# A change to a kernel

A Trainium2 kernel in raw Bass. Each change is traced through the code before it is run; then its result is given, and at the end why.

## The inputs

From the reference program:

~~~python
D_MODEL = 1024
BATCH = 1
SEQ = 1024
DEPTH = 1
MEM_LEN = 256
C_CONV = D_MODEL
CONV_WIDTH = 31
SB_HEADS = 16
SB_HEAD_DIM = D_MODEL // SB_HEADS
D_ATT = SB_HEADS * SB_HEAD_DIM
N_BRANCHES = 2
D_IN = 2 * C_CONV + 3 * D_ATT + N_BRANCHES * D_MODEL
Q_BLOCK = 128
XA_HEADS = 4
XA_HEAD_DIM = D_MODEL // XA_HEADS
PEER_HEADS = 8
PEER_KEYS = 128
PEER_EXPERTS = PEER_KEYS * PEER_KEYS
PEER_QDIM = 256
PEER_HALF = PEER_QDIM // 2
PEER_TOPK = 16
TOK_BLOCK = 128
EPS = 1e-6
kernel_name = "hybrid_conv_stickbreak_peer_block"
_drawn_inputs = setup_inputs
def setup_inputs(seed: int = 0) -> dict:
    key = jax.random.key(seed)
    ks = jax.random.split(key, 26)
    def nrm(k, shape, scale):
        return jax.random.normal(k, shape, jnp.float32) * scale
    def gain(k, shape):
        return 1.0 + 0.01 * jax.random.normal(k, shape, jnp.float32)
    L = DEPTH
    return {
        "x": nrm(ks[0], (BATCH, SEQ, D_MODEL), 1.0),
        "mem": nrm(ks[1], (BATCH, MEM_LEN, D_MODEL), 1.0),
        "norm_mix_g": gain(ks[2], (L, D_MODEL)),
        "w_in": nrm(ks[3], (L, D_MODEL, D_IN), D_MODEL ** -0.5),
        "b_gate": nrm(ks[4], (L, N_BRANCHES * D_MODEL), 0.1),
        "conv_dw_w": nrm(ks[5], (L, CONV_WIDTH, C_CONV), CONV_WIDTH ** -0.5),
        "conv_dw_b": nrm(ks[6], (L, C_CONV), 0.02),
        "conv_ln_g": gain(ks[7], (L, C_CONV)),
        "conv_ln_b": nrm(ks[8], (L, C_CONV), 0.02),
        "w_conv_out": nrm(ks[9], (L, C_CONV, D_MODEL), C_CONV ** -0.5),
        "w_attn_out": nrm(ks[10], (L, D_ATT, D_MODEL), D_ATT ** -0.5),
        "w_out": nrm(ks[11], (L, D_MODEL, D_MODEL), D_MODEL ** -0.5),
        "norm_xattn_g": gain(ks[12], (L, D_MODEL)),
        "norm_mem_g": gain(ks[13], (L, D_MODEL)),
        "w_xq": nrm(ks[14], (L, D_MODEL, D_MODEL), D_MODEL ** -0.5),
        "w_xkv": nrm(ks[15], (L, D_MODEL, 2 * D_MODEL), D_MODEL ** -0.5),
        "w_xo": nrm(ks[16], (L, D_MODEL, D_MODEL), D_MODEL ** -0.5),
        "norm_ffn_g": gain(ks[17], (L, D_MODEL)),
        "w_peer_q": nrm(ks[18], (L, D_MODEL, PEER_HEADS * PEER_QDIM), D_MODEL ** -0.5),
        "peer_sub_keys": nrm(ks[19], (L, 2, PEER_KEYS, PEER_HALF), PEER_HALF ** -0.5),
        "peer_u": nrm(ks[20], (L, PEER_EXPERTS, D_MODEL), D_MODEL ** -0.5),
        "peer_v": nrm(ks[21], (L, PEER_EXPERTS, D_MODEL), PEER_HEADS ** -0.5),
        "norm_final_g": gain(ks[22], (D_MODEL,)),
    }
def setup_inputs(seed=0):
    import zlib
    import numpy as np
    out = dict(_drawn_inputs(seed))
    spreads = {}
    factors = {'norm_mix_g': 4.025,
     'conv_ln_g': 5.307,
     'conv_ln_b': 3.843,
     'norm_xattn_g': 8.0,
     'norm_mem_g': 8.0,
     'norm_ffn_g': 26.352,
     'norm_final_g': 31.792}
    for name, (base, spread) in spreads.items():
        noise = np.random.default_rng([zlib.crc32(name.encode()), seed]).standard_normal(out[name].shape)
        drawn = base * np.exp(spread * noise) if base else spread * noise
        out[name] = __import__('jax').numpy.asarray(drawn.astype(out[name].dtype))
    for name, factor in factors.items():
        out[name] = (out[name] * factor).astype(out[name].dtype)
    return out
~~~

## The kernel

This version passes the check below. Parts that the changes do not touch are left out, as marked.

~~~python
from contextlib import ExitStack
import numpy as np
import concourse.bass as bass
from concourse import mybir
P = 128
D = 1024
T = 1024
M = 256
NC = D // P
NT = T // P
H = 512
TAPS = 31
# ... lines 13 to 20 left out
KEYS = 128
# ... lines 22 to 32 left out
ds = bass.ds
class Phase:
    def __init__(self, nc, tag):
        self.nc, self.tag, self.tensors, self.sems = nc, tag, ExitStack(), []
    def __enter__(self):
        return self
    def sb(self, name, shape, dt=F32):
        return self.tensors.enter_context(self.nc.sbuf_tensor(f"{self.tag}_{name}", shape, dt))
    def at(self, name, shape, dt, offset):
        return self.nc.alloc_sbuf_tensor_at(f"{self.tag}_{name}", shape, dt, offset=offset)
    def ps(self, name, shape):
        return self.tensors.enter_context(self.nc.psum_tensor(f"{self.tag}_{name}", shape, F32))
    def sem(self, name, start=0):
        self.sems.append(self.nc.alloc_semaphore(name=f"{self.tag}_{name}"))
        if start:
            self.nc.gpsimd.sem_inc(self.sems[-1], start)
        return self.sems[-1]
# ... lines 50 to 57 left out
class Rsqrt:
    def __init__(self, m, name, n, room=None):
        self.mean, self.inv, self.rstd = room or [m.sb(f"{name}_{what}", [P, n])[:] for what in ("mean", "inv", "rstd")]
        self.step = m.sem(f"{name}_step")
        self.logged = m.sem(f"{name}_logged")
        self.rooted = m.sem(f"{name}_rooted")
        self.made = m.sem(f"{name}_made")
    def start(self, nc, dve, sums, psum_free):
        for i, (cols, src) in enumerate(sums):
            nc.vector.tensor_scalar(self.mean[:, cols], src, 1.0 / D, EPS, ALU.mult, ALU.add).then_inc(psum_free(i), 1)
        for i in range(len(sums)):
            dve.wait_ge(psum_free(i), 1)
        dve.sem_inc(self.step, 1)
    def root(self, nc, act):
        act.wait_ge(self.step, 1)
        nc.scalar.activation(self.rstd, self.mean, ACT.Ln).then_inc(self.logged, 1)
        act.wait_ge(self.logged, 1)
        nc.scalar.activation(self.rstd, self.rstd, ACT.Exp, scale=-0.5).then_inc(self.rooted, 1)
    def finish(self, nc, dve):
        dve.wait_ge(self.rooted, 1)
        nc.vector.scalar_tensor_tensor(out=self.inv, in0=self.rstd, scalar=-0.5, in1=self.rstd,
                                       op0=ALU.mult, op1=ALU.mult).then_inc(self.step, 1)
        dve.wait_ge(self.step, 2)
        nc.vector.tensor_tensor(self.inv, self.inv, self.mean, ALU.mult).then_inc(self.step, 1)
        dve.wait_ge(self.step, 3)
        nc.vector.scalar_tensor_tensor(out=self.rstd, in0=self.inv, scalar=1.5, in1=self.rstd,
                                       op0=ALU.add, op1=ALU.mult).then_inc(self.made, 1)
class SumSquares:
    def __init__(self, m, sq, total, out):
        self.sq, self.total, self.out = sq, total, out
        self.made, self.added, self.done = m.sem("sq_made"), m.sem("sq_added"), m.sem("sq_summed")
    def square(self, nc, act, k, x):
        if k >= 3:
            act.wait_ge(self.added, k - 1)
        dst = self.sq[:, k % 2] if k else self.total
        nc.scalar.activation(dst, x, ACT.Square).then_inc(self.made, 1)
    def add(self, nc, dve, k):
        dve.wait_ge(self.made, k + 1)
        if k == 0:
            dve.sem_inc(self.added, 1)
            return
        dve.wait_ge(self.added, k)
        nc.vector.tensor_tensor(self.total, self.total, self.sq[:, k % 2], ALU.add).then_inc(self.added, 1)
    def sum(self, nc, pe, ones):
        pe.wait_ge(self.added, NC)
        for h in range(2):
            mm = nc.tensor.matmul(self.out[:, h], ones, self.total[:, h * H:h * H + H], start=True, stop=True)
        mm.then_inc(self.done, 1)
def three_pass(nc, out, terms, first=True, last=True):
    for i, (whi, wlo, xhi, xlo) in enumerate(terms):
        nc.tensor.matmul(out, whi, xhi, start=(first and i == 0), stop=False)
        nc.tensor.matmul(out, whi, xlo, start=False, stop=False)
        mm = nc.tensor.matmul(out, wlo, xhi, start=False, stop=(last and i == len(terms) - 1))
    return mm
# ... lines 112 to 118 left out
    def load(self, sync, stream, n, slot, first=False):
        if not first:
            sync.wait_ge(self.lo_made, n - 1)
        sync.dma_start(self.raw[:, slot], stream[ds(n, 1)].rearrange("a p c n -> (a p) c n")).then_inc(self.loaded[slot], 16)
    def split_high(self, act, n, half, slot):
        act.wait_ge(self.loaded[slot], half * 16 + 16)
        self.nc.scalar.activation(self.hi[:, slot], self.raw[:, slot], ACT.Copy).then_inc(self.hi_made, 1)
    def split_low(self, pool, n, slot):
        pool.wait_ge(self.hi_made, n + 1)
        self.nc.gpsimd.tensor_tensor(self.lo[:, slot], self.raw[:, slot], self.hi[:, slot].bitcast(F32), ALU.subtract
                                     ).then_inc(self.lo_made, 1)
# ... lines 130 to 132 left out
def mixer_phase(nc, xT, gain, wstream, conv_w, y_out, attn_out, gate_out):
    with Phase(nc, "mix") as m:
# ... lines 135 to 138 left out
        NB = NG // 2
# ... lines 140 to 149 left out
        sq = oT
        g_sb = m.sb("gain", [P, NC])
        ones = m.sb("ones", [P, P])
# ... lines 153 to 168 left out
        norm = Rsqrt(m, "norm", T, [b[:].rearrange("p s h -> p (s h)") for b in (ls, lw, wt)])
        gemm = m.ps("gemm", [P, 2, H])
        zps = m.ps("z", [P, 2, H])
        cps = m.ps("c", [P, 2, H])
        ops = m.ps("o", [P, 2, H])
        x_loaded = [m.sem(f"x_loaded{i}") for i in range(4)]
        c_loaded = m.sem("c_loaded")
        const_made = m.sem("const_made")
        squares = SumSquares(m, sq, norm.inv, gemm)
        h_made = m.sem("h_made")
        hhi_made, hlo_made = m.sem("hhi_made"), m.sem("hlo_made")
        group_done = m.sem("group_done")
# ... lines 181 to 231 left out
        TAPS_AT = [(0, 2)] + [(1, 2)] * 9 + [(1, 1), (0, 0)]
# ... lines 233 to 558 left out
def merge_phase(nc, xT, y_in, attn_in, gate_in, wstream, ln_g, ln_b, gate_b, half_out, x_out):
    with Phase(nc, "merge") as m:
        xy = m.sb("xy", [P, NC, T])
        ahi, alo = m.sb("ahi", [P, NC, T], F32R), m.sb("alo", [P, NC, T], F32R)
# ... lines 563 to 567 left out
        norm = Rsqrt(m, "norm", T, (mean[:], part[:, 0], part[:, 1]))
        sq = m.sb("sq", [P, H])
        ones = m.sb("ones", [P, P])
# ... lines 571 to 580 left out
        sq_made, sq_added, var_sum = m.sem("sq_made"), m.sem("sq_added"), m.sem("var_sum")
        sums_read = [m.sem(f"sums_read{h}") for h in range(2)]
        scaled, z_made, zhi_made, zlo_made = m.sem("scaled"), m.sem("z_made"), m.sem("zhi_made"), m.sem("zlo_made")
        group_done = m.sem("group_done")
        bank_read = m.sem("bank_read", start=4)
# ... lines 586 to 591 left out
        x_loaded, x_stored = m.sem("x_loaded"), m.sem("x_stored")
# ... lines 593 to 647 left out
        def _(pe):
            def chunk(n, s, xhi, xlo, made=None):
                w.ready(pe, n)
                for h in range(2):
                    pe.wait_ge(bank_read, n * 2 + (h + 1))
                    hs = slice(h * H, h * H + H)
# ... lines 654 to 679 left out
        def _(act):
# ... lines 681 to 696 left out
            def squares(g0, g1):
# ... lines 698 to 727 left out
        def _(dve):
# ... lines 729 to 748 left out
            def add_squares(g0, g1):
                for g in range(g0, g1):
                    hs = slice((g % 2) * H, (g % 2) * H + H)
# ... lines 752 to 790 left out
            dve.wait_ge(x_loaded, 16)
            def output(n, i, s):
                for h in range(2):
                    x = flat(xy[:, ds(n - 2 * NC, 1), h * H:h * H + H])
# ... lines 795 to 814 stand in the diff
        ones = m.sb("ones", [P, P])
# ... lines 816 to 821 left out
        inv = m.sb("inv", [P, 2, NT])
        prob = m.sb("prob", [P, 2, 2, M])
        pT = m.sb("pT", [P, MT, T])
        gemm = m.ps("gemm", [P, 2, H])
# ... lines 826 to 828 left out
        x_loaded = [m.sem(f"x_loaded{i}") for i in range(2)]
# ... lines 830 to 832 left out
        sq_made, sq_added, sum_done = m.sem("sq_made"), m.sem("sq_added"), m.sem("sum_done")
        sum_read = [m.sem(f"sum_read{h}") for h in range(2)]
        h_made, hhi_made, hlo_made = m.sem("h_made"), m.sem("hhi_made"), m.sem("hlo_made")
        group_done = m.sem("group_done")
        bank_read = m.sem("bank_read", start=2)
        v_turned, v_made = m.sem("v_turned"), m.sem("v_made")
        score_done, top_made, exp_made = m.sem("score_done"), m.sem("top_made"), m.sem("exp_made")
        inv_made, prob_made = m.sem("inv_made"), m.sem("prob_made")
# ... lines 841 to 846 stand in the diff
            return n if n < KV else KV + 2 * (n - KV) + h
        @block.sync
        def _(sync):
            sync.dma_start(mem[:], memT).then_inc(m_loaded, 16)
            for s in range(2):
                w.load(sync, wstream, s, s, first=True)
            sync.dma_start(g_sb[:], gain).then_inc(c_loaded, 16)
            sync.dma_start(mg_sb[:], mem_gain).then_inc(c_loaded, 16)
            for i in range(2):
                sync.dma_start(xq[:, 4 * i:4 * i + 4], x_in[:, 4 * i:4 * i + 4]).then_inc(x_loaded[i], 16)
            def weights(i0, i1):
                with sync.Fori(i0, i1) as i:
                    for s in range(2):
                        w.load(sync, wstream, i * 2 + s, s)
            weights(1, 3 * NC // 2 + 2)
# ... lines 862 to 871 stand in the diff
            pool.wait_ge(made, 1)
            nc.gpsimd.affine_select(out=ident[:], in_=ones[:], pattern=[[-1, P]], compare_op=ALU.is_equal, fill=0.0,
                                    base=0, channel_multiplier=1).then_inc(made, 1)
            with pool.Fori(0, 2 * NC) as i:
# ... lines 876 to 878 left out
        def _(pe):
# ... lines 880 to 908 left out
            def project(n, slot, made=None):
                w.ready(pe, n)
                for h in range(2):
                    pe.wait_ge(bank_read, n * 2 + (h + 1 - KV))
                    hs = slice(h * H, h * H + H)
# ... lines 914 to 968 left out
        def _(act):
# ... lines 970 to 975 left out
            for k in range(NC):
                act.wait_ge(mh_made, k + 1)
                nc.scalar.activation(mhi[:, k], mem[:, k], ACT.Copy).then_inc(mhi_made, 1)
# ... lines 979 to 985 stand in the diff
                nc.scalar.activation(sq[:, k % 2], xq[:, k], ACT.Square).then_inc(sq_made, 1)
            for n in range(KV):
                act.wait_ge(group_done, n + 1)
                if n < NC:
                    nc.scalar.activation(kT[:, n], gemm[:, n % 2, 0:M], ACT.Copy).then_inc(bank_read, 1)
# ... lines 991 to 1023 left out
            for u in range(STEPS + 2):
# ... lines 1025 to 1033 left out
                        nc.scalar.activation(prob[:, s % 2, x], score[:, s % 2, x], ACT.Exp, bias=top[:, hd % 2, t:t + 1],
                                             accum_out=total[:, hd % 2, t:t + 1]).then_inc(exp_made, 1)
# ... lines 1036 to 1045 stand in the diff
            mnorm.start(nc, dve, [(slice(0, M), out[:, 0, 0:M])], lambda h: msum_read)
            mnorm.finish(nc, dve)
# ... lines 1048 to 1052 left out
            for k in range(NC):
                dve.wait_ge(mhi_made, k + 1)
                nc.vector.tensor_tensor(mlo[:, k], mem[:, k], mhi[:, k].bitcast(F32), ALU.subtract).then_inc(mlo_made, 1)
            dve.wait_ge(sq_made, 1)
            dve.sem_inc(sq_added, 1)
# ... lines 1058 to 1064 stand in the diff
            dve.wait_ge(norm.made, 1)
            def values(k):
# ... lines 1067 to 1073 stand in the diff
                    values(k)
                dve.wait_ge(hhi_made, k + 1)
                nc.vector.tensor_tensor(hlo[:, k], xq[:, k], hhi[:, k].bitcast(F32), ALU.subtract).then_inc(hlo_made, 1)
# ... lines 1077 to 1087 left out
            def outputs_low(hd):
                for g in range(2 * HC):
                    dve.wait_ge(ohi_made, 2 * HC * hd + g + 1)
                    k, hs = hd * HC + g // 2, slice(g % 2 * H, g % 2 * H + H)
                    nc.vector.tensor_tensor(hlo[:, k, hs], out[:, g % 2], hhi[:, k, hs].bitcast(F32), ALU.subtract
                                            ).then_inc(olo_made, 1)
            for u in range(STEPS + 1):
# ... lines 1095 to 1100 left out
                    normalise(u - 1)
                if u >= S + 2 and u % S == 2:
# ... lines 1103 to 1115 stand in the diff
        self.nc, self.out, self.pairs_in = nc, out, pairs_in
        self.h_hi, self.h_lo = h_hi, h_lo
        self.t_hi, self.t_lo = m.sb("t_hi", [P, 3, 4, H], F32R), m.sb("t_lo", [P, 3, 4, H], F32R)
        at = (nc.sbuf_base + 31) // 32 * 32
# ... lines 1120 to 1124 left out
        self.ps = m.ps("products", [P, 4, H])
# ... lines 1126 to 1128 left out
        self.done = m.sem("product_done")
        self.copied = m.sem("p1_copied")
        self.added = m.sem("product_added")
        self.freed = [m.sem(f"c_freed{c}", start=1) for c in range(4)]
        self.gelu = m.sem("gelu_made")
    def block(self, c):
        return self.out[:, c // 2, c % 2 * H:c % 2 * H + H]
    def load(self, sync, n):
        if n >= 2:
            sync.wait_ge(self.done, self.NP * (n - 2) + 5)
        sync.dma_start(self.raw[:, n % 2].rearrange("p b n -> p (b n)"),
                       self.pairs_in[n].rearrange("p a c n -> p (a c n)")).then_inc(self.loaded[n % 2], 16)
# ... lines 1141 to 1177 left out
    def product(self, pe, n, s, j, made=None):
        first = isinstance(n, int) and n == 0
        if j != 1:
            group = (0, None, 1, 2, 2, 3, 3)[j]
# ... lines 1182 to 1209 left out
    def add(self, dve, n, j):
        tt, c, ps, count = self.nc.vector.tensor_tensor, self.block, self.ps, n * self.NP
        dve.wait_ge(self.done, count + (j + 1))
        if j == 2:
            dve.wait_ge(self.copied, n + 1)
            dve.wait_ge(self.freed[1], n * 16 + 1)
            tt(c(1), c(0), ps[:, 2], ALU.add).then_inc(self.added, 1)
            dve.wait_ge(self.added, count + 1)
            tt(c(0), c(0), ps[:, 1], ALU.add).then_inc(self.added, 1)
        elif j == 3:
            dve.wait_ge(self.freed[3], n * 16 + 1)
            dve.wait_ge(self.added, count + 1)
            tt(c(3), c(1), ps[:, 3], ALU.add).then_inc(self.added, 1)
        elif j == 4:
            dve.wait_ge(self.freed[2], n * 16 + 1)
            dve.wait_ge(self.added, count + 3)
            tt(c(2), c(3), ps[:, 0], ALU.subtract).then_inc(self.added, 1)
        elif j == 5:
            tt(c(1), c(1), ps[:, 1], ALU.add).then_inc(self.added, 1)
            dve.wait_ge(self.added, count + 4)
            tt(c(3), c(3), ps[:, 1], ALU.add).then_inc(self.added, 1)
        else:
            dve.wait_ge(self.added, count + 5)
            tt(c(1), c(1), ps[:, 2], ALU.add).then_inc(self.added, 1)
def pair_kinds():
    kinds = [0]
    for hd in range(PH):
# ... lines 1237 to 1243 stand in the diff
        N = len(KINDS)
        xT = front[:, 0:8192].rearrange("p (c t) -> p c t", c=NC)
        sc = front[:, 0:2048].rearrange("p (c t n) -> p c t n", c=2, t=NT)
        sc2 = front[:, 2048:4096].rearrange("p (c t n) -> p c t n", c=2, t=NT)
        cand = front[:, 2048:4096].rearrange("p (t n) -> p t n", t=NT)
        cand2 = front[:, 4096:6144].rearrange("p (t n) -> p t n", t=NT)
        hit = front[:, 4096:6144].rearrange("p (t a b) -> p t a b", t=NT, a=K)
        res = front[:, 6144:9216].rearrange("p (r t h k) -> p r t h k", r=3, t=NT, h=PH)
        out = front[:, 9216:11264].rearrange("p (a t) -> p a t", a=2)
# ... lines 1253 to 1259 stand in the diff
        top = m.sb("top", [P, 2, NT, K])
# ... lines 1261 to 1268 left out
        expv = m.sb("expv", [P, NT, K])
# ... lines 1270 to 1279 stand in the diff
        t_made, thi_made, tlo_made = m.sem("t_made"), m.sem("thi_made"), m.sem("tlo_made")
# ... lines 1281 to 1306 left out
        def pair_of(hd, i):
# ... lines 1308 to 1317 stand in the diff
            sync.dma_start(h12, B12).then_inc(h12_stored, 16)
            u = 0
            for n, kind in enumerate(KINDS):
                def store(c):
                    sync.wait_ge(pr.gelu, 4 * u + (1, 4, 2, 3)[c])
                    sync.dma_start(a_out[2 * u + c // 2, :, c % 2 * H:c % 2 * H + H], pr.block(c)).then_inc(pr.freed[c], 16)
# ... lines 1324 to 1355 left out
                prepare(n, n // 2, n % 2)
# ... lines 1357 to 1363 stand in the diff
            pr.product(pe, 0, 0, 0, lambda k: (hlo_made, k + 1))
# ... lines 1365 to 1410 left out
                            turn(g)
# ... lines 1412 to 1420 stand in the diff
                act.wait_ge(h_made, k + 1)
                if k < 4:
                    nc.scalar.activation(h_hi[:, 0, k], xT[:, k, 0:H], ACT.Copy).then_inc(hhi_made, 1)
# ... lines 1424 to 1489 left out
            for i, n in enumerate(range(N - TAIL_PAIRS, N)):
                between = {0: lambda: exponent(PH - 1), 1: four_high, 2: b12_split}.get(i)
                if n == N - 1:
                    def between():
                        act.wait_ge(pr.loaded[(N - 2) % 2], 16 * ((N - 2) // 2 + 2))
                        act.wait_ge(pr.done, 7 * n + 5)
                        nc.scalar.activation(h_hi[:, 1], b12_raw, ACT.Copy).then_inc(b12_high, 1)
# ... lines 1497 to 1499 left out
            dve.sem_inc(held, 1)
# ... lines 1501 to 1509 stand in the diff
            dve.wait_ge(c_loaded, 32)
            def h_low(k):
                dve.wait_ge(hhi_made, k + 1)
                if k < 4:
                    tt(h_lo[:, 0, k], xT[:, k, 0:H], h_hi[:, 0, k].bitcast(F32), ALU.subtract).then_inc(hlo_made, 1)
                else:
# ... lines 1516 to 1521 stand in the diff
                    h_low(k - 1)
# ... lines 1523 to 1539 left out
            def gates(hd):
# ... lines 1541 to 1599 left out
                def add(i, j):
                    pr.add(dve, pair_of(hd, i)[0], j)
# ... lines 1602 to 1681 left out
            def turned_low(g):
                b = g % 2
                dve.wait_ge(high_read, g + 1)
                hs = slice(b * H, b * H + H)
# ... lines 1686 to 1688 left out
            for i, n in enumerate(range(N - TAIL_PAIRS, N)):
                for j in range(2, 7):
# ... lines 1691 to 1696 left out
                    if n == N - 1 and j == 5:
                        dve.wait_ge(b12_high, 1)
                        tt(h_lo[:, 1], b12_raw, h_hi[:, 1].bitcast(F32), ALU.subtract).then_inc(b12_low, 1)
class Experts1:
    def __init__(self, nc, m, h_hi, h_lo, u_stream, a_out):
        self.nc, self.h_hi, self.h_lo, self.u_stream, self.a_out = nc, h_hi, h_lo, u_stream, a_out
        at = (nc.sbuf_base + 31) // 32 * 32
# ... lines 1704 to 1723 stand in the diff
            act.wait_ge(self.done, 2 * (n - 2) + 2)
        self.nc.scalar.activation(self.hi[:, n % 2], self.raw[:, n % 3], ACT.Copy).then_inc(self.hi_made, 1)
    def split_low(self, pool, n):
        pool.wait_ge(self.hi_made, n + 1)
        self.nc.gpsimd.tensor_tensor(self.lo[:, n % 3], self.raw[:, n % 3], self.hi[:, n % 2].bitcast(F32), ALU.subtract
                                     ).then_inc(self.lo_made, 1)
    def product(self, pe, n, h):
        pe.wait_ge(self.lo_made, n + 1)
        if n:
            pe.wait_ge(self.gelu, 2 * n + h - 1)
        mm = three_pass(self.nc, self.ps[:, h], [(self.hi[:, n % 2, k], self.lo[:, n % 3, k],
                                                  self.h_hi[:, k // 4 * 2 + h, k % 4], self.h_lo[:, k // 4 * 2 + h, k % 4])
                                                 for k in range(NC)])
# ... lines 1737 to 1760 stand in the diff
        stage = m.sb("stage", [P, KEYS, P])
        ex = Experts1(nc, m, h_hi, h_lo, u_stream, a_out)
        iota = m.sb("iota", [P, KEYS], F16)
        ps = m.ps("g", [P, NB, 4, KEYS])
        E = 4
        NG = KEYS // E
        NQ = 4
        QC = NC // NQ
        QG = 2 * QC
        SG = NQ * QG
        KB = 1024
# ... lines 1772 to 1778 stand in the diff
        alo = [m.at(f"alo{par}", [P, E, T], F32R, at) for par, at in enumerate((stage_at + 48 * KB, h_hi_at + 48 * KB))]
        g_sb = m.sb("gain", [P, NC])
        ones = m.sb("ones", [P, P])
        ops = ps[:].rearrange("p (d h) x k -> p d h (x k)", d=QC)
# ... lines 1783 to 1789 left out
        stored = m.sem("stored")
        c_loaded, ones_made = m.sem("c_loaded"), m.sem("ones_made")
        x_loaded = [m.sem(f"x_loaded{q}") for q in range(NQ)]
# ... lines 1793 to 1795 left out
        vhi_made, vlo_made = m.sem("vhi_made"), m.sem("vlo_made")
# ... lines 1797 to 1799 left out
        added = m.sem("added", start=QG)
        token_half = [slice(h * H, h * H + H) for h in range(2)]
# ... lines 1802 to 1807 left out
        sum_done = [m.sem(f"sum_done{h}") for h in range(2)]
# ... lines 1809 to 1834 left out
        def _(sync):
# ... lines 1836 to 1842 left out
            def load_values(q, i, j):
                if j is not None:
                    sync.wait_ge(vlo_made, j)
                sync.dma_start(vraw[:, q], v_stream[i, q].rearrange("a p e n -> (a p) e n")).then_inc(v_loaded[q], 16)
            def beside(half):
                if half == -1:
# ... lines 1849 to 1854 stand in the diff
                    load_tile(1, ds(1, 1), None)
                if half == 4:
                    sync.wait_ge(stored, 16 * NS * NT)
# ... lines 1858 to 1866 left out
            for n in range(TILES):
                ex.store(sync, SELECT_TILES, n, 0)
                beside(2 * n - (2 * TILES - REST))
                if n + 3 < TILES:
                    ex.load(sync, n + 3)
# ... lines 1872 to 1882 stand in the diff
                    load_tile(e, ds(g * E + (E + e), 1), g * E + (e + 1))
                    load_gates(e, ds(g * E + (E + e), 1))
                for q in range(NQ):
# ... lines 1886 to 1891 left out
        def split_low(eng, low, raw, high):
            return eng.tensor_tensor(low, raw, high.bitcast(F32), ALU.subtract)
        @block.gpsimd
        def _(pool):
            nc.gpsimd.iota(iota[:], pattern=[[1, KEYS]], base=0, channel_multiplier=0,
                           allow_small_or_imprecise_dtypes=True).then_inc(iota_made, 1)
            for n in range(TILES):
                ex.split_low(pool, n)
            nc.gpsimd.memset(ones[:], 1.0).then_inc(ones_made, 1)
            pool.wait_ge(g_done, N * NB)
# ... lines 1902 to 1908 stand in the diff
            dve.wait_ge(iota_made, 1)
# ... lines 1910 to 1913 left out
            def one_hot(dst, row, n):
                keys = iota[:].rearrange("p (k a) -> p k a", a=2).unsqueeze(1).to_broadcast([P, B, KEYS // 2, 2])
# ... lines 1916 to 1932 left out
            def split(g, par, e):
                dve.wait_ge(ahi_made, g * E + (e + 1))
                split_low(nc.vector, alo[par][:, e], act[:, e], ahi[par][:, e]).then_inc(alo_made, 1)
            def add(g, w):
# ... lines 1937 to 1943 stand in the diff
                split(0, 0, e)
# ... lines 1945 to 1951 stand in the diff
                    if following and w % 3 == 2 and w // 3 < E:
                        split(g + 1, 1 - par, w // 3)
            def add_last(h, k):
                dve.wait_ge(o_done, (NG - 1) * SG + (2 * SG + NC * h + k + 1))
                nc.vector.tensor_tensor(acc[:, k, token_half[h]], acc[:, k, token_half[h]], ops[:, k % QC, h], ALU.add
                                        ).then_inc(added, 1)
            def sum_square(h, k):
                dve.wait_ge(squared[h], k + 1)
                if k >= 2:
                    dve.wait_ge(summed[h], k - 1)
                nc.vector.tensor_tensor(total_of[h], total_of[h], square_of[h][:, k % 2], ALU.add).then_inc(summed[h], 1)
# ... lines 1963 to 1997 left out
        def _(pe):
# ... lines 1999 to 2013 left out
            def body(g, par):
                for w in range(SG):
                    q, d, h = w // QG, w // 2 % QC, w % 2
                    if w % QG == 0:
                        pe.wait_ge(vhi_made, g * NQ + (q + 1))
                        pe.wait_ge(vlo_made, g * NQ + (q + 1))
                    pe.wait_ge(added, g * SG + (w + 1))
                    hs, dp = slice(h * H, h * H + H), slice(d * P, d * P + P)
                    for e in range(E):
# ... lines 2023 to 2029 stand in the diff
                pe.wait_ge(summed[h], NC - 1)
                nc.tensor.matmul(sums[:, h], ones[:], total_of[h], start=True, stop=True).then_inc(sum_done[h], 1)
            def last(g, par):
                for w in range(SG):
                    h, k = w // NC, w % NC
                    q, d = k // QC, k % QC
                    if h == 0 and d == 0:
                        pe.wait_ge(vhi_made, g * NQ + (q + 1))
                        pe.wait_ge(vlo_made, g * NQ + (q + 1))
                    pe.wait_ge(added, g * SG + (1, 3)[w] if w < 2 else g * SG + (w + 3))
                    dp = slice(d * P, d * P + P)
                    for e in range(E):
# ... lines 2042 to 2048 stand in the diff
                        pe.wait_ge(ones_made, 1)
# ... lines 2050 to 2053 left out
        def _(act_eng):
# ... lines 2055 to 2106 left out
            def square(h, k):
                act_eng.wait_ge(added, QG + (NG - 1) * SG + NC * h + k + 1)
                if k >= 3:
                    act_eng.wait_ge(summed[h], k - 2)
                nc.scalar.activation(square_of[h][:, k % 2] if k else total_of[h], acc[:, k, token_half[h]], ACT.Square
                                     ).then_inc(squared[h], 1)
# ... lines 2113 to 2120 left out
def build(nc, a, out):
# ... lines 2122 to 2124 left out
    conv, attn, half, logits = scratch("conv", full), scratch("attn", full), scratch("half", full), scratch("logits", [P, 2, NC, T])
    x1, x2, h12 = scratch("x1", full), scratch("x2", full), scratch("h12", [P, 4, H])
    gelu_u, gates = scratch("gelu_u", [KEYS, P, T]), scratch("gates", [NT, P, KEYS + 8, P])
# ... lines 2128 to 2140 stand in the diff
    import concourse.bacc as bacc
    from concourse.bass_utils import run_bass_kernel_spmd
# ... lines 2143 to 2171 left out
        "peer_u": u_tiles[SELECT_TILES:],
# ... lines 2173 to 2183 left out
~~~

## The check

Each version is built for the chip and then run in the instruction-level simulator with its race detector on. The run must end, and the outputs must be finite and agree with the reference within bounds. A version can fail by a data race, a semaphore race, a deadlock, NaN or inf, wrong values, a read of memory that it has not written, or a refusal by the build. The simulator fills memory that was never written with NaN and refuses most reads of bytes that still belong to an earlier tile.

## Change 1, to the kernel above

~~~diff
--- before.py
+++ after.py
@@ -795,20 +795,21 @@
                     dve.wait_ge(group_done, n * 2 + (h + 1))
                     nc.vector.tensor_tensor(x, x, banks[:, 2 * s + h], ALU.add).then_inc(bank_read, 1)
             pairs(dve, output, NC, 3 * NC // 2)
-def cross_attention_phase(nc, x_in, gain, memT, mem_gain, wstream, x_out):
+def cross_attention_phase(nc, front, x_in, gain, memT, mem_gain, wstream, x_out):
     with Phase(nc, "xattn") as m:
         HC = NC // XH
         MT = M // P
         S = NT // 2
         STEPS = XH * S
-        xq = m.sb("xq", [P, NC, T])
+        xq = front[:, 0:8192].rearrange("p (c t) -> p c t", c=NC)
+        x_total = front[:, 10240:11264]
         hhi, hlo = m.sb("hhi", [P, NC, T], F32R), m.sb("hlo", [P, NC, T], F32R)
         mem = m.sb("mem", [P, NC, M])
         mhi, mlo = m.sb("mhi", [P, NC, M], F32R), m.sb("mlo", [P, NC, M], F32R)
         w = WeightStream(nc, m)
         msq = m.sb("msq", [P, NC, M])
         sq = msq[:].rearrange("p c t -> p (c t)").rearrange("p (b t) -> p b t", b=2)
-        norm = Rsqrt(m, "norm", T)
+        norm = Rsqrt(m, "norm", T, (front[:, 9216:10240], x_total, front[:, 8192:9216]))
         mnorm = Rsqrt(m, "mnorm", M)
         total_sq = norm.inv
         g_sb, mg_sb = m.sb("gain", [P, NC]), m.sb("mgain", [P, NC])
@@ -841,6 +842,7 @@
         turned_done, pT_made = m.sem("turned_done"), m.sem("pT_made")
         out_done, ohi_made, olo_made = m.sem("out_done"), m.sem("ohi_made"), m.sem("olo_made")
         x_back, x_stored = m.sem("x_back"), m.sem("x_stored")
+        x_squared, x_summed = m.sem("x_squared"), m.sem("x_summed")
         block = m.block()
         KV = 2 * NC
         def group(n, h=0):
@@ -862,10 +864,10 @@
             sync.wait_ge(score_done, STEPS)
             sync.dma_start(xq[:], x_in).then_inc(x_back, 16)
             weights(3 * NC // 2 + 2, 2 * NC)
-            for k in range(NC):
+            for k in range(NC - 1):
                 sync.wait_ge(bank_read, group(3 * NC + k, 1) + 3)
                 sync.dma_start(x_out[:, k], xq[:, k]).then_inc(x_stored, 16)
-            sync.wait_ge(x_stored, 16 * NC)
+            sync.wait_ge(x_stored, 16 * (NC - 1))
         @block.gpsimd
         def _(pool):
             nc.gpsimd.memset(ones[:], 1.0).then_inc(made, 1)
@@ -979,7 +981,7 @@
             def square(k):
                 act.wait_ge(x_loaded[k // 4], 16)
                 if k == 0:
-                    nc.scalar.activation(total_sq[:], xq[:, k], ACT.Square).then_inc(sq_made, 1)
+                    nc.scalar.activation(total_sq, xq[:, k], ACT.Square).then_inc(sq_made, 1)
                     return
                 if k >= 3:
                     act.wait_ge(sq_added, k - 1)
@@ -1036,10 +1038,19 @@
                 if u >= 2:
                     copy_turned(u - 2)
             outputs_high(XH - 1)
-            with act.Fori(3 * NC // 2, 2 * NC - 1) as i:
-                for s in range(2):
-                    act.wait_ge(group_done, (i * 2 + s) * 2 + (2 - KV))
-                    w.split_high(act, i * 2 + (s + 2), i + 1, s)
+            def square_out(k, h):
+                hs, i = slice(h * H, h * H + H), 2 * k + h
+                act.wait_ge(bank_read, group(3 * NC + k, h) + 3)
+                if k >= 2:
+                    act.wait_ge(x_summed, i - 3)
+                nc.scalar.activation(sq[:, h, 0:H] if k else x_total[:, hs], xq[:, k, hs], ACT.Square).then_inc(x_squared, 1)
+            for k in range(NC):
+                n = 3 * NC + k
+                square_out(k, 0)
+                act.wait_ge(group_done, n * 2 + (2 - KV))
+                if n + 2 < 4 * NC:
+                    w.split_high(act, n + 2, n // 2 + 1, n % 2)
+                square_out(k, 1)
         @block.vector
         def _(dve):
             dve.wait_ge(msum_done, 1)
@@ -1058,7 +1069,7 @@
             for k in range(1, NC):
                 dve.wait_ge(sq_made, k + 1)
                 dve.wait_ge(sq_added, k)
-                nc.vector.tensor_tensor(total_sq[:], total_sq[:], sq[:, k % 2], ALU.add).then_inc(sq_added, 1)
+                nc.vector.tensor_tensor(total_sq, total_sq, sq[:, k % 2], ALU.add).then_inc(sq_added, 1)
             dve.wait_ge(sum_done, 1)
             norm.start(nc, dve, [(slice(h * H, h * H + H), out[:, h]) for h in range(2)], lambda h: sum_read[h])
             norm.finish(nc, dve)
@@ -1067,7 +1078,7 @@
                 dve.wait_ge(v_turned, k + 1)
                 nc.vector.tensor_copy(v[:, :, k * P:k * P + P], turned[:, k % 2, :, 0:P]).then_inc(v_made, 1)
             for k in range(NC):
-                nc.vector.scalar_tensor_tensor(out=xq[:, k], in0=xq[:, k], scalar=g_sb[:, k:k + 1], in1=norm.rstd[:],
+                nc.vector.scalar_tensor_tensor(out=xq[:, k], in0=xq[:, k], scalar=g_sb[:, k:k + 1], in1=norm.rstd,
                                                op0=ALU.mult, op1=ALU.mult).then_inc(h_made, 1)
             for k in range(NC):
                 if k < NC - 1:
@@ -1103,13 +1114,20 @@
                     outputs_low((u - 2) // S - 1)
             outputs_low(XH - 1)
             dve.wait_ge(x_back, 16)
-            with dve.Fori(3 * NC // 2, 2 * NC) as i:
-                for s in range(2):
-                    n = i * 2 + s
-                    for h in range(2):
-                        x = xq[:, ds(n - 3 * NC, 1), h * H:h * H + H].rearrange("p a t -> p (a t)")
-                        dve.wait_ge(group_done, n * 2 + (h + 1 - KV))
-                        nc.vector.tensor_tensor(x, x, gemm[:, h], ALU.add).then_inc(bank_read, 1)
+            def sum_square(i):
+                hs = slice(i % 2 * H, i % 2 * H + H)
+                dve.wait_ge(x_squared, i + 1)
+                if i >= 4:
+                    dve.wait_ge(x_summed, i - 3)
+                nc.vector.tensor_tensor(x_total[:, hs], x_total[:, hs], sq[:, i % 2, 0:H], ALU.add).then_inc(x_summed, 1)
+            for k in range(NC):
+                for h in range(2):
+                    x = xq[:, k, h * H:h * H + H]
+                    dve.wait_ge(group_done, (3 * NC + k) * 2 + (h + 1 - KV))
+                    nc.vector.tensor_tensor(x, x, gemm[:, h], ALU.add).then_inc(bank_read, 1)
+                    if 2 * k + h >= 3:
+                        sum_square(2 * k + h - 1)
+            sum_square(2 * NC - 1)
 class PairProducts:
     NP = 7
     def __init__(self, m, nc, h_hi, h_lo, out, pairs_in):
@@ -1237,7 +1255,7 @@
         for i in range(PAIRS_PER_HEAD):
             kinds.append(hd + 1 if i == QUERY_AT and hd < PH - 1 else None)
     return kinds + [None] * TAIL_PAIRS
-def select_phase(nc, h_hi, h_lo, h_hi_at, front, x_in, gain, keysT, pairs_in, a_out, h12):
+def select_phase(nc, h_hi, h_lo, front, x_out, gain, keysT, pairs_in, a_out, h12):
     with Phase(nc, "select") as m:
         K = TOPK
         KINDS = pair_kinds()
@@ -1253,7 +1271,6 @@
         parts = front[:, 0:4096].bitcast(F16).rearrange("p (r t a) -> p r t a", r=4, a=2)
         pr = PairProducts(m, nc, h_hi, h_lo, out, pairs_in)
         norm = Rsqrt(m, "norm", T, (front[:, 9216:10240], front[:, 10240:11264], front[:, 8192:9216]))
-        sq = m.at("sq", [P, 2, T], F32, h_hi_at + 4 * 3 * 4 * H)
         g_sb = m.sb("gain", [P, NC])
         ones, ident = m.sb("ones", [P, P]), m.sb("ident", [P, P])
         keys = m.sb("keys", [P, 2, KEYS])
@@ -1270,10 +1287,10 @@
         total, inv = m.sb("total", [P, NT]), m.sb("inv", [P, NT])
         scps = m.ps("scps", [P, 2, NT, KEYS])
         turned = scps[:].rearrange("p c (b x) n -> p (c b) (x n)", b=2)
-        x_loaded = [m.sem(f"x_loaded{i}") for i in range(4)]
+        x_stored = m.sem("x_stored")
         c_loaded = m.sem("c_loaded")
         made = m.sem("made")
-        squares = SumSquares(m, sq, norm.inv, pr.ps)
+        sum_done = m.sem("sum_done")
         sum_read = [m.sem(f"sum_read{h}") for h in range(2)]
         h_made, hhi_made, hlo_made = m.sem("h_made"), m.sem("hhi_made"), m.sem("hlo_made")
         h12_stored = m.sem("h12_stored")
@@ -1308,10 +1325,9 @@
             return hd * PAIRS_PER_HEAD + (1 + i), hd * (PAIRS_PER_HEAD // 2) + (1 + i) // 2, (1 + i) % 2
         @block.sync
         def _(sync):
-            for i in range(4):
-                sync.dma_start(xT[:, 2 * i:2 * i + 2, :], x_in[:, 2 * i:2 * i + 2, :]).then_inc(x_loaded[i], 16)
-            for n in range(2):
-                pr.load(sync, n)
+            pr.load(sync, 0)
+            sync.dma_start(x_out[:, NC - 1], xT[:, NC - 1]).then_inc(x_stored, 16)
+            pr.load(sync, 1)
             sync.dma_start(g_sb[:], gain).then_inc(c_loaded, 16)
             sync.dma_start(keys[:], keysT).then_inc(c_loaded, 16)
             sync.wait_ge(h_made, 4)
@@ -1357,7 +1373,9 @@
         @block.tensor
         def _(pe):
             pe.wait_ge(made, 3)
-            squares.sum(nc, pe, ones[:])
+            for h in range(2):
+                mm = nc.tensor.matmul(pr.ps[:, h], ones[:], norm.inv[:, h * H:h * H + H], start=True, stop=True)
+            mm.then_inc(sum_done, 1)
             pe.wait_ge(c_loaded, 32)
             for h in range(2):
                 pe.wait_ge(sum_read[h], 1)
@@ -1412,9 +1430,6 @@
         @block.scalar
         def _(act):
             nc.scalar.preload_act_table_set("natural_log_exp_and_others")
-            for k in range(NC):
-                act.wait_ge(x_loaded[k // 2], 16)
-                squares.square(nc, act, k, xT[:, k])
             norm.root(nc, act)
             pr.high(act, 0, 0, 0, 0)
             def h_high(k):
@@ -1501,9 +1516,7 @@
         @block.vector
         def _(dve):
             tt, ts = nc.vector.tensor_tensor, nc.vector.tensor_single_scalar
-            for k in range(NC):
-                squares.add(nc, dve, k)
-            dve.wait_ge(squares.done, 1)
+            dve.wait_ge(sum_done, 1)
             norm.start(nc, dve, [(slice(h * H, h * H + H), pr.ps[:, h]) for h in range(2)], lambda h: sum_read[h])
             norm.finish(nc, dve)
             dve.wait_ge(norm.made, 1)
@@ -1516,6 +1529,8 @@
                     tt(h_lo[:, 2:4, k - 4], xT[:, k].rearrange("p (n t) -> p n t", n=2), h_hi[:, 2:4, k - 4].bitcast(F32),
                        ALU.subtract).then_inc(hlo_made, 1)
             for k in range(NC):
+                if k == NC - 1:
+                    dve.wait_ge(x_stored, 16)
                 nc.vector.scalar_tensor_tensor(out=xT[:, k], in0=xT[:, k], scalar=g_sb[:, k:k + 1], in1=norm.rstd,
                                                op0=ALU.mult, op1=ALU.mult).then_inc(h_made, 1)
                 if k:
@@ -1704,20 +1719,21 @@
         self.lo = m.sb("ulo", [P, 3, NC, P], F32R)
         self.raw = m.at("uraw", [P, 3, NC, P], F32, at)
         self.hi = m.sb("uhi", [P, 2, NC, P], F32R)
-        self.out = m.sb("ugelu", [P, 2, H])
+        self.out = m.sb("ugelu", [P, 3, H])
         self.ps = m.ps("a", [P, 2, H])
         self.loaded = [m.sem(f"u_loaded{s}") for s in range(3)]
         self.hi_made, self.lo_made = m.sem("uhi_made"), m.sem("ulo_made")
         self.done = m.sem("a_done")
         self.gelu = m.sem("a_gelu")
-        self.stored = [m.sem(f"a_stored{h}") for h in range(2)]
+        self.stored = [m.sem(f"a_stored{s}") for s in range(3)]
     def load(self, sync, n):
         if n >= 3:
             sync.wait_ge(self.done, 2 * (n - 3) + 2)
         sync.dma_start(self.raw[:, n % 3], self.u_stream[n]).then_inc(self.loaded[n % 3], 16)
     def store(self, sync, tile0, n, h):
         sync.wait_ge(self.gelu, 2 * n + h + 1)
-        sync.dma_start(self.a_out[tile0 + n, :, h * H:h * H + H], self.out[:, h]).then_inc(self.stored[h], 16)
+        s = (2 * n + h) % 3
+        sync.dma_start(self.a_out[tile0 + n, :, h * H:h * H + H], self.out[:, s]).then_inc(self.stored[s], 16)
     def split_high(self, act, n):
         act.wait_ge(self.loaded[n % 3], n // 3 * 16 + 16)
         if n >= 2:
@@ -1737,24 +1753,25 @@
         mm.then_inc(self.done, 1)
     def activate(self, act, n, h):
         act.wait_ge(self.done, 2 * n + h + 1)
-        if n:
-            act.wait_ge(self.stored[h], 16 * n)
-        self.nc.scalar.activation(self.out[:, h], self.ps[:, h], ACT.Gelu_apprx_tanh).then_inc(self.gelu, 1)
-def spread_value_phase(nc, h_hi, h_lo, h_hi_at, front, u_stream, a_out, g_out, x_in, v_stream, final_gain, out):
+        s, before = (2 * n + h) % 3, (2 * n + h) // 3
+        if before:
+            act.wait_ge(self.stored[s], 16 * before)
+        self.nc.scalar.activation(self.out[:, s], self.ps[:, h], ACT.Gelu_apprx_tanh).then_inc(self.gelu, 1)
+def spread_value_phase(nc, h_hi, h_lo, h_hi_at, front, front_at, u_stream, a_out, g_out, x_in, v_stream, final_gain, out):
     with Phase(nc, "spread") as m:
         B = 16
         NB = B // 4
         STEPS = P // B
         N = NT * STEPS
         PER = 4
-        FIRST, BETWEEN = 6, 2
+        FIRST, BETWEEN = 5, 3
         TILES = KEYS - SELECT_TILES
         NS = 4
         REST = 2 * (TILES - PER * (NT - 1)) - FIRST - BETWEEN
         parts = front[:, 0:4096].bitcast(F16).rearrange("p (r t a) -> p r t a", r=4, a=2)
         one1 = front[:, 4096:7168].bitcast(F16).rearrange("p (b t n) -> p b t n", b=3, t=B)
         gate0 = front[:, 7168:11264].bitcast(F16).rearrange("p (b i t n) -> p b i t n", b=2, i=2, t=B)
-        front_at = h_hi_at + 2 * 4 * 4 * H * 4
+        gate2_at = (nc.sbuf_base + 31) // 32 * 32
         gate2 = m.sb("gate2", [P, 2, B, KEYS], F16)
         gate = (gate0[:, 0], gate0[:, 1], gate2[:])
         stage_at = (nc.sbuf_base + 31) // 32 * 32
@@ -1772,7 +1789,8 @@
         acc = m.at("acc", [P, NC, T], F32, h_hi_at)
         act = m.at("act", [P, E, T], F32, front_at)
         vraw = m.at("vraw", [P, NQ, E, QC * P], F32, front_at + 16 * KB)
-        vlo = m.at("vlo", [P, NQ, E, QC * P], F32R, front_at + 32 * KB)
+        vlo = [m.at(f"vlo{q}", [P, E, QC * P], F32R, front_at + (32 + 4 * q) * KB if q < 3 else gate2_at) for q in range(NQ)]
+        x_first = [m.at(f"x_first{k}", [P, T], F32, gate2_at + (4, 0)[k] * KB) for k in range(QC)]
         graw = m.at("graw", [P, E, T], F32, stage_at)
         vhi = m.at("vhi", [P, NQ, E, QC * P], F32R, stage_at + 16 * KB)
         ahi = [m.at(f"ahi{par}", [P, E, T], F32R, at) for par, at in enumerate((stage_at + 32 * KB, h_hi_at + 32 * KB))]
@@ -1849,6 +1867,8 @@
                     sync.wait_ge(gated, 2 * N)
                     sync.wait_ge(one1_made, N)
                     sync.wait_ge(g_done, N * NB)
+                    for k in range(QC):
+                        sync.dma_start(x_first[k][:], x_in[:, k]).then_inc(x_loaded[0], 16)
                     load_tile(0, ds(0, 1), None)
                     load_values(0, ds(0, 1), None)
                 if half == 3:
@@ -1872,11 +1892,11 @@
                 ex.store(sync, SELECT_TILES, n, 1)
                 beside(2 * n + 1 - (2 * TILES - REST))
             sync.wait_ge(ex.done, 2 * TILES)
-            for q in range(NQ):
+            for q in range(1, NQ):
                 part = slice(q * QC, q * QC + QC)
                 sync.dma_start(acc[:, part], x_in[:, part]).then_inc(x_loaded[q], 16)
-            for h in range(2):
-                sync.wait_ge(ex.stored[h], 16 * TILES)
+            for s in range(3):
+                sync.wait_ge(ex.stored[s], 16 * (2 * TILES // 3))
             sync.dma_start(g_sb[:], final_gain).then_inc(c_loaded, 16)
             with sync.Fori(0, NG - 1) as g:
                 for e in range(E):
@@ -1902,7 +1922,9 @@
             def body(g, par):
                 for q in range(NQ):
                     pool.wait_ge(vhi_made, g * NQ + (q + 1))
-                    split_low(nc.gpsimd, vlo[:, q], vraw[:, q], vhi[:, q]).then_inc(vlo_made, 1)
+                    if isinstance(g, int) and g == 0 and q == 3:
+                        pool.wait_ge(added, 2 * QG)
+                    split_low(nc.gpsimd, vlo[q][:], vraw[:, q], vhi[:, q]).then_inc(vlo_made, 1)
             groups(pool, body, body)
         @block.vector
         def _(dve):
@@ -1937,7 +1959,8 @@
                 q, d, h = w // QG, w // 2 % QC, w % 2
                 k = q * QC + d
                 dve.wait_ge(o_done, g * SG + (2 * SG + w + 1))
-                nc.vector.tensor_tensor(acc[:, k, h * H:h * H + H], acc[:, k, h * H:h * H + H], ops[:, d, h], ALU.add
+                before = x_first[k] if isinstance(g, int) and g == 0 and q == 0 else acc[:, k]
+                nc.vector.tensor_tensor(acc[:, k, h * H:h * H + H], before[:, h * H:h * H + H], ops[:, d, h], ALU.add
                                         ).then_inc(added, 1)
             for e in range(E):
                 weigh(0, 0, e)
@@ -1945,7 +1968,7 @@
             def body(g, par, following=True):
                 for w in range(SG):
                     if isinstance(g, int) and g == 0 and w % QG == 0:
-                        dve.wait_ge(x_loaded[w // QG], 16)
+                        dve.wait_ge(x_loaded[w // QG], 16 if w else 16 * QC)
                     add(g, w)
                     if following and w % 3 == 0 and w // 3 < E:
                         weigh(g + 1, 1 - par, w // 3)
@@ -2023,7 +2046,7 @@
                         if w == 0:
                             pe.wait_ge(ahi_made, g * E + (e + 1))
                             pe.wait_ge(alo_made, g * E + (e + 1))
-                        mm = three_pass(nc, ops[:, d, h], [(vhi[:, q, e, dp], vlo[:, q, e, dp], ahi[par][:, e, hs], alo[par][:, e, hs])],
+                        mm = three_pass(nc, ops[:, d, h], [(vhi[:, q, e, dp], vlo[q][:, e, dp], ahi[par][:, e, hs], alo[par][:, e, hs])],
                                         first=(e == 0), last=(e == E - 1))
                     mm.then_inc(o_done, 1)
             def sum_squares(h):
@@ -2042,7 +2065,7 @@
                         if w == 0:
                             pe.wait_ge(ahi_made, g * E + (e + 1))
                             pe.wait_ge(alo_made, g * E + (e + 1))
-                        mm = three_pass(nc, ops[:, d, h], [(vhi[:, q, e, dp], vlo[:, q, e, dp], ahi[par][:, e, token_half[h]],
+                        mm = three_pass(nc, ops[:, d, h], [(vhi[:, q, e, dp], vlo[q][:, e, dp], ahi[par][:, e, token_half[h]],
                                                             alo[par][:, e, token_half[h]])], first=(e == 0), last=(e == E - 1))
                     mm.then_inc(o_done, 1)
                     if w == NC + 2:
@@ -2128,13 +2151,14 @@
     mixer_phase(nc, a["x"], a["mix_gain"], a["w_mix"], a["conv_w"], conv, attn, logits)
     merge_phase(nc, a["x"], conv, attn, logits.rearrange("p b c t -> p (b c) t"), a["w_merge"], a["ln_g"], a["ln_b"],
                 a["gate_b"], half, x1)
-    cross_attention_phase(nc, x1, a["x_gain"], a["mem"], a["mem_gain"], a["w_cross"], x2)
     with ExitStack() as tensors:
+        front_at = (nc.sbuf_base + 31) // 32 * 32
+        front = tensors.enter_context(nc.sbuf_tensor("front", [P, 11264], F32))
+        cross_attention_phase(nc, front, x1, a["x_gain"], a["mem"], a["mem_gain"], a["w_cross"], x2)
         h_hi_at = (nc.sbuf_base + 31) // 32 * 32
         h_hi, h_lo = [tensors.enter_context(nc.sbuf_tensor(name, [P, 4, 4, H], F32R)) for name in ("h_hi", "h_lo")]
-        front = tensors.enter_context(nc.sbuf_tensor("front", [P, 11264], F32))
-        select_phase(nc, h_hi, h_lo, h_hi_at, front, x2, a["ffn_gain"], a["keys"], a["select_pairs"], gelu_u, h12)
-        spread_value_phase(nc, h_hi, h_lo, h_hi_at, front, a["peer_u"], gelu_u, gates, x2, a["peer_v"], a["final_gain"], out)
+        select_phase(nc, h_hi, h_lo, front, x2, a["ffn_gain"], a["keys"], a["select_pairs"], gelu_u, h12)
+        spread_value_phase(nc, h_hi, h_lo, h_hi_at, front, front_at, a["peer_u"], gelu_u, gates, x2, a["peer_v"], a["final_gain"], out)
 def kernel(x, mem, norm_mix_g, w_in, b_gate, conv_dw_w, conv_dw_b, conv_ln_g, conv_ln_b,
            w_conv_out, w_attn_out, w_out, norm_xattn_g, norm_mem_g, w_xq, w_xkv, w_xo,
            norm_ffn_g, w_peer_q, peer_sub_keys, peer_u, peer_v, norm_final_g):
~~~

### Trace

1. Hunks in order.
- Cross attention: `xq` and the three `norm` buffers become slices of `front`; sems `x_squared` and `x_summed` are new. Sync stores 7 chunks of `x_out` instead of 8. ACT's and DVE's last projection loops are unrolled and gain squares and sums into `x_total`.
- Select: `sq`, `squares` and `x_loaded` go. PE sums `norm.inv` directly, and sync stores chunk 7 of `x_out`.
- Experts1: `out` grows from 2 to 3 slots, with 3 `stored` sems.
- Spread: `FIRST, BETWEEN` become 5, 3. `vlo` is cut in four, with part 3 at `gate2_at`. `x_first` replaces the load of `acc[:, 0:2]`, and pool gains a wait on `added`.
- Build: `front` is allocated before the cross phase, ahead of `h_hi`.

2. Cross layout. `xq` takes front 0:8192, rstd 8192:9216, mean 9216:10240 and inv (`x_total`) 10240:11264. The old `xq` took 32768 bytes and the norm 12288, together 45056. `front` is 11264*4 = 45056, so the phase does not grow. Select's `xT` has the same 0:8192 layout, and its `norm.inv` is front[10240:11264], the same bytes as `x_total`. The name therefore matches the writer.

3. Could `square_out` run ahead of the addition? `bank_read` starts at 2 and `group(n,h)` is 16+2(n-16)+h. For k=0, h=0, n=24: group is 32, and the wait of 35 is reached by that addition's own increment (2+32+1). For k=7, h=1, group is 47 and the wait is 50. Both are the right increment.

4. Are the two `sq` halves reused safely? With i=2k+h, i=0,1 write `x_total`; i=2,3 write `sq[:, 0]` and `sq[:, 1]` with no wait, long after the first norm's adds, and `bank_read` from later DVE work orders them. i=4 waits `x_summed` 1, which is `sum_square(2)`, the reader of slot 0. i=15 waits 12, which is `sum_square(13)`, slot 1. On DVE, `sum_square(i)` waits `x_squared` i+1, so i=2 needs 3 squares, the two initial writes among them. For i=4 it waits `x_summed` 1, the earlier add to the same half. The chain holds to i=15.

5. Could this chain deadlock? After adding (k,0), DVE runs `sum_square(2k-1)`, needing `square_out(k-1,1)`. ACT reaches that after `group_done` of n-1, which DVE already consumed, and after a `split_high` that waits on a weight load. PE's group n needs only the `bank_read` of n-1. Nothing depends on an addition DVE has yet to make. The split arguments are n+2, n//2+1, n%2: for n=24 that is (26, 13, 0), equal to the old i=12, s=0; the last is n=29, as before.

6. Is the first square into `x_total` safe against the earlier use as `norm.inv`? Its last reader is DVE's `finish`, and DVE passes `norm.made` before the additions whose `bank_read` ACT awaits. That closes it.

7. Phase boundary: the last `sum_square(15)` is awaited by no printed line, and select's PE reads `norm.inv` after only `pe.wait_ge(made, 3)`. The order rests on the block's end, whose lines are left out. Other results cross the same way: `h_lo[:, 1]`, written at the end of select's DVE, is read in the next phase, though a wait on `b12_low` may stand in unseen lines. This stays a residual risk.

8. Select. PE issues two matmuls, and `sum_done` rides on the second; the Trainium skill's TensorE page says MATMULs complete in program order, so both banks are ready. DVE then starts the norm. `finish` overwrites inv only after that. The chunk 7 store reads `xT[:, 7]`, and DVE waits `x_stored` 16 before overwriting it at k=7. That wait also lands the store before spread reads x2. Chunks 0..6 were awaited with 16*7. The removed `x_loaded` waits guarded a DMA that no longer exists.

9. Experts1 slots. i=2n+h: i=0,1,2 have `before` 0; i=3 waits `stored[0]` 16; i=7 waits `stored[1]` 32, two stores (1 and 4). All are exact. The end waits 16*(2*TILES//3) on each sem, which covers every store only when 2*TILES is divisible by 3. `SELECT_TILES` is left out, so that is not settled; a remainder would leave a store that these waits do not cover.

10. Space in spread: h_hi and h_lo 65536, front 45056, gate2 8192, stage 65536: 184320. `ulo` 12288 (`uraw` sits at a given address), `uhi` 8192, `ugelu` 6144: 210944. iota 256, gain 32, ones 512: 211744. The limit is about 212,800, leaving about 1,100 bytes. Unseen tensors in 1783 to 1789 could matter, but no printed line shows one.

11. `vlo` and `x_first`. Parts 0..2 take front 32 to 44 KiB, the end of `front`. Part 3 is 4*256*4 = 4 KiB at `gate2_at`; `x_first[0]` takes 4 to 8 KiB and `x_first[1]` 0 to 4 KiB. So part 3 overlaps `x_first[1]`. Is the first write of part 3 held? Pool waits `added` 2*QG = 8; `added` starts at 4, so four DVE adds are done: w=0..3, exactly q=0, both chunks and halves. All reads of `x_first` precede it.

12. Does that wait close a cycle? PE's w=0..3 need only `vhi` and `vlo` of q=0, and `added` 1..4, already given by the start value. DVE's adds 0..3 have `weigh(1,1,0)` and `split(1,1,0)` between them; the latter needs `ahi_made` 5. ACT's order there is left out, but no printed wait ties it to part 3. PE at w=12 wants `vlo_made` 4, after DVE's four adds. No cycle shows.

13. The `x_first` loads follow `gated` 2N, `one1_made` N and `g_done` N*NB, so gate2 is finished with. Two DMAs give 32, and DVE waits 16*QC = 32 at w=0.

14. DVE now writes `acc[:, 0:2]`, over `h_hi`, without sync's `ex.done` wait. Can expert products still be reading? The add waits `o_done` from a PE matmul of group 0. Provided group 0 follows the expert products in PE's queue (2000s lines left out), completion in program order closes it. Chunks 2..7 are still loaded after `ex.done`.

15. `FIRST + BETWEEN` stays 8, so `REST` and the sync loop's half numbers are unchanged. Whether odd boundaries suit the interleaving is in left-out lines.

16. Forecast: no fault follows from the printed lines. The riskiest new access is part 3 of `vlo` over `x_first[1]`, closed by `pool.wait_ge(added, 2 * QG)`. Residual doubt lies in the tile count modulo 3, the phase end and the roughly 1,100 spare bytes. A pass is expected.

Verdict before the run: it passes the check (chance of passing: 75 in 100).

### Result

The version passed the check. It also gave the right result on a Trainium2 chip.

## Why change 1 passed

A near version failed with a data race:

~~~text
RaceCondition: Single-core race (core 0)
WRITE(spread_x_first_17052) without proper synchronization with prior op WRITE(spread_stage) which is Activation instruction #2369, but this WRITE is only synchronized with Activation instructions through #2368. The current op is SDMA packets on HWDGE queue of SP (qSPDynamicHW) engines 0,1,2,3,4,5,6,7,8,9,10,11,12,13,14,15 (#558 on engine 0).
Prior Instruction I-24572 : ACT Activation wait:S[spread_g_done]>=253 out=[dt.float32@spread_stage_set+112:[[16384, 128], [128, 128], [1, 4]]] in=[dt.float32@spread_g_set:[[2048, 128], [1, 128], [128, 4]], 0, 0.000030517578125, 0] func=ActivationFunctionType.Copy  update:S[spread_staged]++1
[cut]
~~~

From that version to this one (the hunks that bear on the fault; 4 others are left out):

~~~diff
--- before.py
+++ after.py
@@ -1758,5 +1758,5 @@
             act.wait_ge(self.stored[s], 16 * before)
         self.nc.scalar.activation(self.out[:, s], self.ps[:, h], ACT.Gelu_apprx_tanh).then_inc(self.gelu, 1)
-def spread_value_phase(nc, h_hi, h_lo, h_hi_at, front, u_stream, a_out, g_out, x_in, v_stream, final_gain, out):
+def spread_value_phase(nc, h_hi, h_lo, h_hi_at, front, front_at, u_stream, a_out, g_out, x_in, v_stream, final_gain, out):
     with Phase(nc, "spread") as m:
         B = 16
@@ -1772,5 +1772,5 @@
         one1 = front[:, 4096:7168].bitcast(F16).rearrange("p (b t n) -> p b t n", b=3, t=B)
         gate0 = front[:, 7168:11264].bitcast(F16).rearrange("p (b i t n) -> p b i t n", b=2, i=2, t=B)
-        front_at = h_hi_at + 2 * 4 * 4 * H * 4
+        gate2_at = (nc.sbuf_base + 31) // 32 * 32
         gate2 = m.sb("gate2", [P, 2, B, KEYS], F16)
         gate = (gate0[:, 0], gate0[:, 1], gate2[:])
@@ -1790,6 +1790,6 @@
         act = m.at("act", [P, E, T], F32, front_at)
         vraw = m.at("vraw", [P, NQ, E, QC * P], F32, front_at + 16 * KB)
-        vlo = m.at("vlo", [P, NQ, E, QC * P], F32R, front_at + 32 * KB)
-        x_first = m.at("x_first", [P, QC, T], F32, front_at + 40 * KB)
+        vlo = [m.at(f"vlo{q}", [P, E, QC * P], F32R, front_at + (32 + 4 * q) * KB if q < 3 else gate2_at) for q in range(NQ)]
+        x_first = [m.at(f"x_first{k}", [P, T], F32, gate2_at + (4, 0)[k] * KB) for k in range(QC)]
         graw = m.at("graw", [P, E, T], F32, stage_at)
         vhi = m.at("vhi", [P, NQ, E, QC * P], F32R, stage_at + 16 * KB)
@@ -1868,5 +1868,6 @@
                     sync.wait_ge(one1_made, N)
                     sync.wait_ge(g_done, N * NB)
-                    sync.dma_start(x_first[:], x_in[:, 0:QC]).then_inc(x_loaded[0], 16)
+                    for k in range(QC):
+                        sync.dma_start(x_first[k][:], x_in[:, k]).then_inc(x_loaded[0], 16)
                     load_tile(0, ds(0, 1), None)
                     load_values(0, ds(0, 1), None)
@@ -1922,7 +1923,7 @@
                 for q in range(NQ):
                     pool.wait_ge(vhi_made, g * NQ + (q + 1))
-                    if isinstance(g, int) and g == 0 and q == 2:
+                    if isinstance(g, int) and g == 0 and q == 3:
                         pool.wait_ge(added, 2 * QG)
-                    split_low(nc.gpsimd, vlo[:, q], vraw[:, q], vhi[:, q]).then_inc(vlo_made, 1)
+                    split_low(nc.gpsimd, vlo[q][:], vraw[:, q], vhi[:, q]).then_inc(vlo_made, 1)
             groups(pool, body, body)
         @block.vector
@@ -2152,4 +2153,5 @@
                 a["gate_b"], half, x1)
     with ExitStack() as tensors:
+        front_at = (nc.sbuf_base + 31) // 32 * 32
         front = tensors.enter_context(nc.sbuf_tensor("front", [P, 11264], F32))
         cross_attention_phase(nc, front, x1, a["x_gain"], a["mem"], a["mem_gain"], a["w_cross"], x2)
@@ -2157,5 +2159,5 @@
         h_hi, h_lo = [tensors.enter_context(nc.sbuf_tensor(name, [P, 4, 4, H], F32R)) for name in ("h_hi", "h_lo")]
         select_phase(nc, h_hi, h_lo, front, x2, a["ffn_gain"], a["keys"], a["select_pairs"], gelu_u, h12)
-        spread_value_phase(nc, h_hi, h_lo, h_hi_at, front, a["peer_u"], gelu_u, gates, x2, a["peer_v"], a["final_gain"], out)
+        spread_value_phase(nc, h_hi, h_lo, h_hi_at, front, front_at, a["peer_u"], gelu_u, gates, x2, a["peer_v"], a["final_gain"], out)
 def kernel(x, mem, norm_mix_g, w_in, b_gate, conv_dw_w, conv_dw_b, conv_ln_g, conv_ln_b,
            w_conv_out, w_attn_out, w_out, norm_xattn_g, norm_mem_g, w_xq, w_xkv, w_xo,
~~~

The place most easily broken is the base of the tensors laid over `front`. The change allocates `front` before `h_hi` and `h_lo`, so the old `front_at = h_hi_at + 2 * 4 * 4 * H * 4` (65536 bytes on) now names the first byte after `h_lo`, which is `gate2`. In the kernel before the change, `front` followed `h_lo`, so the same formula named `front`.

The near version kept the formula. Its `x_first` at `front_at + 40 * KB` skipped `gate2` (8 KiB) and fell 32 KiB into `stage`. The sync waits before that DMA (`gated`, `one1_made`, `g_done`) do not cover all of ACT's copies into `stage`. The message names that pair: the `x_first` write against Activation #2369 on `spread_stage`, ordered only through #2368.

This version takes `front_at` from `nc.sbuf_base` just before `front` is allocated and passes it in. Since `front` is 44 KiB and `h_hi` now follows it, it also moves `x_first` and the last part of `vlo` into `gate2`, whose users those waits cover; `pool.wait_ge(added, 2 * QG)` orders the part that shares bytes with `x_first[1]`. The deciding rule, that an alias needs waits for every user of the bytes beneath it, comes from the code's addresses and the message.

The trace in hindsight. The forecast was right. Step 13 decided it, with step 11: the loads into `gate2` follow `gated`, `one1_made` and `g_done`, and the overlap with `vlo` part 3 is held until `added` reaches 8. Two clauses claim too much, without changing the verdict. Step 5 says that PE's group n needs "only" the `bank_read` of n-1, but `project` also calls `w.ready(pe, n)`; ACT splits those weights two groups earlier, from n=26 on after an addition that DVE has already made. Step 12 says that PE's w=0..3 need "only" `vhi`, `vlo` and `added`, but at w=0 PE also waits on `ahi_made` and `alo_made`; DVE runs `split(0, 0, e)`, which makes the latter, before its adds. Step 11 placed `vlo` at the end of `front` without testing that `front_at` still names `front` after the reorder, which is the near version's fault. Steps 7, 9, 10, 12, 14 and 15 rested partly on left-out lines. The pass settles that the phase end, the final store waits and the roughly 1,100 spare bytes raised no failure; it does not show that 2*TILES is divisible by 3.

To carry over. When a change reorders allocations, recompute every hand-written address derived from a neighbour, then check that the waits before the first write through each alias cover all users of the bytes now beneath it.
